# A change to a kernel

A Trainium2 kernel in Tile. Each change is traced through the code before it is run; then its result is given, and at the end why.

## The inputs

From the reference program:

~~~python
D_MODEL = 1024
BATCH = 1
SEQ = 512
DEPTH = 2
D_MIX = D_MODEL
ATT_HEADS = 8
ATT_HEAD_DIM = 64
ATT_WIDTH = ATT_HEADS * ATT_HEAD_DIM
MLSTM_HEADS = 4
MLSTM_HEAD_DIM = 128
MLSTM_WIDTH = MLSTM_HEADS * MLSTM_HEAD_DIM
Q_RANK = 256
N_IDX_HEADS = 8
IDX_DIM = 64
INDEX_TOPK = 256
Q_BLOCK = 128
MLSTM_CHUNK = 64
CONV_WIDTH = 4
FFN_HIDDEN = -(-8 * D_MODEL // (3 * 256)) * 256
ROPE_THETA = 10000.0
EPS = 1e-6
IN_SPLITS = (Q_RANK, ATT_WIDTH, ATT_WIDTH, IDX_DIM, N_IDX_HEADS,
             MLSTM_WIDTH, MLSTM_WIDTH, MLSTM_WIDTH, MLSTM_WIDTH, MLSTM_HEADS, MLSTM_HEADS)
IN_COLS = sum(IN_SPLITS)
HEAD_DIM = 64
NSA_HEADS = 8
NSA_KV_HEADS = 2
NSA_GROUP = NSA_HEADS // NSA_KV_HEADS
SB_HEADS = 8
CMP_BLOCK = 32
CMP_STRIDE = 16
SLC_BLOCK = 64
SLC_TOPK = 16
WINDOW = 512
WIN_QBLOCK = 128
SLC_QCHUNK = 64
SB_QBLOCK = 128
D_FF = 2816
CONV_WIDTH_2 = 3
RMS_EPS = 1e-6
NEG_INF = -1e30
FORCE_BONUS = 1e4
NSA_WIDTH = NSA_HEADS * HEAD_DIM
KV_WIDTH = NSA_KV_HEADS * HEAD_DIM
def setup_inputs(seed=0):
    out = dict(first_inputs(seed))
    for name, value in second_inputs(seed + 1).items():
        if name != "x":
            out[name + "_2"] = value
    return out
def setup_inputs(seed=0):
    import zlib
    import numpy as np
    out = dict(_drawn_inputs(seed))
    spreads = {}
    factors = {'conv_b': 8.0,
     'b_igate': 64.0,
     'mlstm_out_norm': 2.816,
     'ck_pe_2': 34.662,
     'ck_b1_2': 64.0,
     'cv_pe_2': 8.0,
     'cv_b1_2': 8.0,
     'g_post_mix_2': 2.807,
     'g_pre_ffn_2': 2.709,
     'conv_b_2': 5.125,
     'g_post_ffn_2': 3.806}
    for name, (base, spread) in spreads.items():
        noise = np.random.default_rng([zlib.crc32(name.encode()), seed]).standard_normal(out[name].shape)
        drawn = base * np.exp(spread * noise) if base else spread * noise
        out[name] = jnp.asarray(drawn.astype(out[name].dtype))
    for name, factor in factors.items():
        out[name] = (out[name] * factor).astype(out[name].dtype)
    return out
~~~

## The kernel

This version passes the check below. Parts that the changes do not touch are left out, as marked.

~~~python
import math
import numpy as np
import concourse.bass as bass
import concourse.tile as tile
from concourse import mybir
from concourse._compat import with_exitstack
from concourse.masks import make_identity
F32 = mybir.dt.float32
F32R = mybir.dt.float32r
I32 = mybir.dt.int32
AF = mybir.ActivationFunctionType
ALU = mybir.AluOpType
PSUM = bass.MemoryType.PSUM
DRAM = bass.MemoryType.DRAM
P = 128
T = 512
D = 1024
KT = D // P
FT = 22
NB = T // P
EPS = 1e-6
NEG = -1e30
UNITS = 73
RAW = 4
HL = 4
PJ = 2
LO2 = 0
PC = 1
PS1 = 0b1001
PS2 = 0b1100101
PO1 = 0b10101010101
PO2 = 0b10001010101
PF1 = 0b100001100110
PF2 = 0b101111100111
PD1 = 0b1010100110111
PD2 = 0b1010001010001
EARLY = 6
PAIRS = 4
PH1 = 128
PH2 = 144
PXM = 182
SA = 0
LA = 2
LAG = 3
LOA = 40
NO = 7
LB = 1
LC = 4
LD = 2
WIN = 0
KF = 3
KM = 1
KO = 2
KD = 1
ND = 5
NW = 100
SW = 57
NG = 0
LO1 = 1
TK = 15
GONE = -3.2e38
FUTURE = -2.0e38
MAGIC = 12582912.0
EXP, LN_EXP, SILU, GELU = 0, 6, 18, 11
TABLES = {AF.Ln: LN_EXP, AF.Exp: LN_EXP, AF.Silu: SILU, AF.Tanh: SILU, AF.Sin: SILU, AF.Gelu_apprx_tanh: GELU}
SERVES = {EXP: (AF.Exp, AF.Tanh), LN_EXP: (AF.Ln, AF.Exp), SILU: (AF.Silu, AF.Tanh, AF.Sin), GELU: (AF.Gelu_apprx_tanh, AF.Tanh)}
TWO_PI = 2.0 * math.pi
# ... lines 68 to 70 left out
PI_IN = 3.1415925
HALVES = (slice(0, 256), slice(256, 512))
FULL = slice(0, T)
# ... lines 74 to 81 left out
_n = 0
for _name, _w in (("mix_pre", 8), ("mix_post", 8), ("ffn_pre", 8), ("ffn_post", 8), ("cw", 132), ("cb", 44),
                  ("ckpe", 16), ("cvpe", 16), ("b1", 2)):
    B2[_name] = _n
    _n += _w
N2 = _n
T1 = {"up": (5, 24), "cv0": (-32.5, -7), "va": (16.5, 43.5), "ix1": (24.5, 25), "ix2": (16, 20.5), "ix3": (32, 49),
      "cv1": (17.5, 41.5), "cv2": (41.5, 42), "cv3": (42.5, 66.5), "tk1": (40.5, 61), "tk2": (30.5, 61),
      "tk3": (80, 95.5), "pj0": (46.5, 52.5), "pj1": (56.5, 80.5), "ml0": (40, 52.5), "ml1": (66.5, 83),
      "ml2": (62, 103.5), "ml3": (91.5, 120.5), "at": (78, 139.5, 2.5), "md": (89.5, 151.5)}
T2 = {"sv": (-3.5, 18.5), "cm": (12, 33.5), "q0": (21.5, 36.5), "q1": (36.5, 65), "ks": (24.5, 25),
      "kw": (21.5, 31.5), "va": (30, 45), "c0": (36.5, 47), "c1": (72, 85.5), "ns": (45, 155, 2),
      "sb": (158.5, 238, 0), "g0": (52, 142), "g1": (180.5, 222), "d0": (215, 251.5), "d1": (251.5, 284)}
MARKS = []
def steps(it, n):
    for _ in range(n):
        next(it, None)
        yield
def seq(*parts):
    for p in parts:
        yield from p
NET = []
def dbg(g):
    while g.gi_yieldfrom is not None and hasattr(g.gi_yieldfrom, "gi_code") and g.gi_code.co_name in ("seq",):
        g = g.gi_yieldfrom
    l = g.gi_frame.f_locals if g.gi_frame else {}
    NET[0].mark(g.gi_code.co_name + "".join(str(l[v]) for v in ("g", "t", "bi", "pr", "hd") if v in l and isinstance(l[v], int)))
def run(steps):
    while True:
        try:
            dbg(steps)
            next(steps)
        except StopIteration as e:
            return e.value
def weave(*threads):
    live = [[0, n, s] for s, n in threads]
    while live:
        t = min(live, key=lambda t: (t[0] + 0.5) / t[1])
        t[0] += 1
        try:
            dbg(t[2])
            next(t[2])
            yield
        except StopIteration:
            live.remove(t)
class Task:
    def __init__(self, gen, n, start, end, after=None):
        self.gen, self.n, self.start, self.end, self.after = gen, n, start, end, after or {}
        self.i, self.done = 0, False
    def due(self):
        return self.start + (self.i + 0.5) / self.n * (self.end - self.start)
    def ready(self):
        return all(t.done for t in self.after.get(self.i, ()))
    def step(self):
        self.i += 1
        try:
            dbg(self.gen)
            next(self.gen)
        except StopIteration:
            self.done = True
def timeline(*tasks):
    live = list(tasks)
    while live:
        t = min((t for t in live if t.ready()), key=Task.due)
        t.step()
        if t.done:
            live.remove(t)
class Net:
    def __init__(self, ctx, tc, A, out):
# ... lines 151 to 155 left out
        self.ahead = 90
# ... lines 157 to 163 left out
        pool = lambda name, **kw: ctx.enter_context(tc.tile_pool(name=name, bufs=1, **kw))
        self.cp = pool("const")
        self.wp = pool("weights")
        self.up = ctx.enter_context(tc.tile_pool(name="units", bufs=1, reuse_waits="tile"))
# ... lines 168 to 170 left out
        self.ident = self.cp.tile([P, P], F32, name="ident")
        make_identity(nc, self.ident)
        self.ones = self.cp.tile([P, P], F32, name="ones")
        nc.vector.memset(self.ones, 1.0)
        self.ones_r = self.cp.tile([P, P], F32R, name="ones_r")
        nc.scalar.activation(self.ones_r, self.ones, AF.Copy)
        self.eps = self.cp.tile([P, 1], F32, name="eps")
        nc.vector.memset(self.eps, EPS)
        self.cmask = self.cp.tile([P, T], F32, name="cmask")
# ... lines 180 to 182 left out
        self.tri = self.cp.tile([P, P], F32, name="tri")
        nc.gpsimd.memset(self.tri, 0.0)
        nc.gpsimd.affine_select(self.tri, self.tri, [[-1, P]], ALU.is_ge, NEG, base=0, channel_multiplier=1)
        self.x = [self.unit("x") for _ in range(KT)]
        for k in range(KT):
            nc.sync.dma_start(self.x[k], A["xT"][:, k, :])
    def mark(self, label):
        MARKS.append((int(self.nc.get_next_instruction_name().split("-")[1]), label))
    def nm(self, s):
        self.uid += 1
        return f"{s}_{self.uid}"
    def unit(self, s="u", dt=F32, shape=None):
        return self.up.tile(shape or [P, T], dt, tag="u", bufs=UNITS, name=self.nm(s))
    def half(self, s="hf", dt=F32):
        return self.unit(s, dt, [P, 256])
    def ps(self, s="ps"):
        if s == "pj" and PJ:
            return self.pp.tile([P, T], F32, tag="pj", bufs=PJ, name=self.nm(s))
        return self.pp.tile([P, T], F32, tag="ps", bufs=8 - PJ, name=self.nm(s))
    def split(self, src, hi, lo, lo_eng=None):
        self.nc.scalar.activation(hi, src, AF.Copy)
        (lo_eng or self.nc.vector).tensor_tensor(lo, src, hi.bitcast(F32), ALU.subtract)
    def load(self, src):
        n = src.shape[-1]
        raw = self.wp.tile([P, 1024], F32, tag="raw", bufs=RAW, name=self.nm("raw"))
        hi = self.wp.tile([P, 1024], F32R, tag="hi", bufs=HL, name=self.nm("whi"))
        lo = self.wp.tile([P, 1024], F32R, tag="lo", bufs=HL, name=self.nm("wlo"))
        with self.tc.high_priority(self.ahead):
            self.nc.sync.dma_start(raw[:, :n], src)
            nc_ = self.nc
            nc_.scalar.activation(hi[:, :n], raw[:, :n], AF.Copy)
        with self.tc.high_priority(self.ahead - LOA):
            (self.lo_eng or nc_.vector).tensor_tensor(lo[:, :n], raw[:, :n], hi[:, :n].bitcast(F32), ALU.subtract)
        return hi, lo
    def act(self, out, in_, func, **kw):
        at = TABLES[func] if self.tables is None or func not in SERVES[self.tables] else self.tables
        self.use(at)
        j = self.nc.scalar.activation(out, in_, func, **kw).ins
        self.behind(j, self.table_load)
        self.users.append(j.name)
    def sigmoid(self, out, in_):
        self.act(out, in_, AF.Exp, scale=-1.0)
        self.act(out, out, AF.Ln, bias=1.0)
        self.act(out, out, AF.Exp, scale=-1.0)
    def use(self, at):
        if at != self.tables:
            i = mybir.InstLoadActFuncSet(name=self.nc.get_next_instruction_name(), act_func_set_id=at, ins=[], outs=[])
            i = self.nc.scalar.add_instruction(i).ins
            for n in self.users:
                self.behind(i, n)
            self.tables, self.table_load, self.users = at, i.name, []
    def behind(self, inst, name):
        dep = mybir.DependencyInfo(mybir.DependencyClass.NoSync, mybir.DependencyReason.DATA)
        self.tc.add_manual_dep(inst, name, dep, reason="order of issue")
    def paced(self, j):
        self.pe.append(j.ins.name)
        if WIN and len(self.pe) > WIN:
            self.behind(j.ins, self.pe[-1 - WIN])
        return j
    def matmul(self, *args, **kw):
        return self.paced(self.nc.tensor.matmul(*args, **kw))
    def transpose(self, *args):
        return self.paced(self.nc.tensor.transpose(*args))
    def mm3(self, out, lh, ll, rh, rl, start, stop):
        mm = self.matmul
        first = mm(out, lh, rh, start=start, stop=False).ins
        mm(out, lh, rl, start=False, stop=False)
        mm(out, ll, rh, start=False, stop=stop)
        return first
    def fm(self, ps, w, off, act, cs, ks, first=True, last=True):
        hi, lo = w
        ah, al = act
        n = len(ks)
        for i, k in enumerate(ks):
            o = off + (k - min(ks)) * P
            c = slice(o, o + P)
            mm = self.mm3(ps[:, cs], hi[:, c], lo[:, c], ah(k, cs), al(k, cs), first and i == 0, last and i == n - 1)
            if i == 0 and self.fence:
                self.behind(mm, self.fence)
        self.last_fm = mm.name
    def ln_exp_rstd(self, ps, r, n):
        self.act(r, ps, AF.Ln, bias=self.eps[0:ps.shape[0]], scale=1.0 / n)
        self.act(r, r, AF.Exp, scale=-0.5)
    def fm_one(self, src, act, tag="pj"):
        ps = self.ps(tag)
        self.fm(ps, self.load(src), 0, act, FULL, range(KT))
        return ps
# ... lines 270 to 287 left out
    def norms(self, y, sqs, g, nxt, late):
        if nxt is None:
            steps = [lambda i=i: self.post_norm(HALVES[i], y, sqs, g, True) for i in range(2)]
            return {0: steps[0]}, steps[1], (None, None)
        h = self.new_h()
        post = [lambda i=i: self.post_norm(HALVES[i], y, sqs, g) for i in range(2)]
        pre = [lambda i=i: self.pre_norm(HALVES[i], *nxt, *h) for i in range(2)]
        self.pending = pre[1]
        if late == 0:
            return {0: lambda: (post[0](), pre[0]())}, post[1], h
        return {0: post[0], late: pre[0]}, post[1], h
    def fm_split(self, chunks, act, pool, more=None):
        tiles = [self.ps("pj" if i < PJ else "ps") for i, _ in enumerate(chunks)]
        begin = {LC if more is None else LD: self.pending}
        middle = {} if more is None else {0: lambda: run(steps(more, 4))}
        self.in_halves([(i, [src]) for i, src in enumerate(chunks)], KF if more is None else KM,
                       lambda i, ws, hs, _: self.fm(tiles[i], ws[0], 0, act, hs, range(KT)), pool,
                       begin, middle)
        return tiles
    def fm_fed(self, chunks, toks, n, act, feed):
        tiles = [self.ps("pj" if i < PJ else "ps") for i, _ in enumerate(chunks)]
        toks_ps = [self.ps("tk")[:, :n] for _ in range(NB)]
# ... lines 310 to 334 left out
            ps = self.ps("tk")
# ... lines 336 to 345 left out
    def tok(self, *args):
        run(self.tok_steps(*args))
    def pre_norm(self, hs, gs, sh, hh, hl):
        nc, x = self.nc, self.x
        ps = self.ps("nrm")
# ... lines 351 to 361 left out
        ts = []
# ... lines 363 to 384 left out
        ps = self.ps("nrm")
# ... lines 386 to 401 left out
        ss, last = self.unit("ssy"), self.unit("sql")
        def one(f, ws, cs, end):
            ps = self.ps("op")
            for i, ((ks, _), w) in enumerate(zip(chunks(f), ws)):
                self.fm(ps, w, 0, act, cs, ks, first=i == 0, last=i == len(ws) - 1)
            nc.scalar.activation(y(f, cs), ps[:, cs], AF.Copy)
            sq = ss if f == 0 else last if end else self.unit("sqy")
            nc.scalar.activation(sq[:, cs], ps[:, cs], AF.Square)
            if f and not end:
                nc.vector.tensor_tensor(ss[:, cs], ss[:, cs], sq[:, cs], ALU.add)
# ... lines 412 to 419 left out
    def spill(self):
        if self.xd is None:
            self.xd = self.A["xT"]
            return
        self.xd = self.dp.tile([P, KT, T], F32, tag="xd", bufs=2, name=self.nm("xd"))
        for k in range(KT):
            self.nc.sync.dma_start(self.xd[:, k, :], self.x[k])
    def unspill(self):
        self.x = [self.unit("x") for _ in range(KT)]
        for k in range(KT):
            self.nc.sync.dma_start(self.x[k], self.xd[:, k, :])
    def new_h(self):
        hh = [self.unit("hh", F32R) for _ in range(KT)]
        hl = [self.unit("hl", F32R) for _ in range(KT)]
        return hh, hl
    @staticmethod
    def acc(hh, hl):
        return (lambda k, cs: hh[k][:, cs]), (lambda k, cs: hl[k][:, cs])
    def rope_tables(self, pos):
        nc = self.nc
        cos = self.cp.tile([P, T], F32, tag="cos", name=self.nm("cos"))
        sin = self.cp.tile([P, T], F32, tag="sin", name=self.nm("sin"))
# ... lines 442 to 459 left out
        self.cos, self.sin = cos, sin
    def rope(self, pa, pb, n=P):
        nc = self.nc
        r = slice(0, n)
        t1, t2, t3, t4 = (self.unit("rp") for _ in range(4))
        nc.vector.tensor_tensor(t1[r], pa[r], self.cos[r], ALU.mult)
        nc.vector.tensor_tensor(t2[r], pb[r], self.sin[r], ALU.mult)
        nc.gpsimd.tensor_tensor(t1[r], t1[r], t2[r], ALU.subtract)
        nc.vector.tensor_tensor(t3[r], pb[r], self.cos[r], ALU.mult)
        nc.vector.tensor_tensor(t4[r], pa[r], self.sin[r], ALU.mult)
        nc.gpsimd.tensor_tensor(t3[r], t3[r], t4[r], ALU.add)
        return t1, t3
    def gather(self, o1, o2, i, odd):
        t = self.unit("gt")
        for q, o in enumerate((o1, o2)):
            r = 64 * odd + 32 * q
            self.nc.sync.dma_start(t[r:r + 32, :], o[32 * i:32 * i + 32, :])
        return t
    def q_stack(self, t, odd, scale=1.0):
        q = self.unit("qs", F32R)
        s, o = slice(64 * odd, 64 * odd + 64), slice(64 - 64 * odd, 128 - 64 * odd)
        self.nc.scalar.activation(q[s], t[s], AF.Copy, scale=scale)
        self.nc.vector.scalar_tensor_tensor(q[o], t[s], scale, q[s].bitcast(F32), ALU.mult, ALU.subtract)
        return q
    def k_stack(self, t, odd):
        k, kl = self.unit("ks", F32R), self.unit("kl", F32R)
        s, o = slice(64 * odd, 64 * odd + 64), slice(64 - 64 * odd, 128 - 64 * odd)
        self.nc.gpsimd.memset(kl[o].bitcast(F32), 0.0)
        self.nc.scalar.activation(k[s], t[s], AF.Copy)
        self.nc.scalar.activation(k[o], t[s], AF.Copy)
        self.nc.vector.tensor_tensor(kl[s], t[s], k[s].bitcast(F32), ALU.subtract)
        return k, kl
    def scores(self, ps, q, k, n, qs):
        mm = self.matmul
        mm(ps[:, :n], q[:, qs], k[0][:, :n], start=True, stop=False)
        mm(ps[:, :n], q[:, qs], k[1][:, :n], start=False, stop=True)
    def softmax(self, ps, n, mask, gate=None):
        nc = self.nc
        p = self.unit("p")
        st = self.sp.tile([P, 12], F32, tag="st", bufs=8, name=self.nm("st"))
        nc.vector.tensor_tensor_reduce(p[:, :n], ps[:, :n], mask, 1.0, 3.4e38, ALU.add, ALU.min, st[:, 0:1])
        self.act(p[:, :n], p[:, :n], AF.Exp, bias=st[:, 0:1], scale=-1.0, accum_out=st[:, 1:2])
        nc.vector.reciprocal(st[:, 2:3], st[:, 1:2])
        if gate is None:
            nc.vector.tensor_scalar(p[:, :n], p[:, :n], st[:, 2:3], None, ALU.mult)
        else:
            nc.vector.tensor_scalar(p[:, :n], p[:, :n], st[:, 2:3], gate, ALU.mult, ALU.mult)
        return p
    def mod_chunk(self, l, c):
        raw = self.wp.tile([P, 1024], F32, tag="raw", bufs=RAW, name=self.nm("wm"))
        self.nc.sync.dma_start(raw, self.A["w_mod"][l, c])
        self.nc.vector.tensor_tensor_reduce(raw, raw, self.cact, 1.0, 0.0, ALU.mult, ALU.add, self.mod[l][:, c:c + 1])
    def first(self, hh, hl):
        nc, mod, par = self.nc, self.mod[0], self.par[0]
        ps = self.ps("nrm")
# ... lines 515 to 521 left out
        for k in range(KT):
# ... lines 523 to 528 left out
            nc.vector.scalar_tensor_tensor(t, self.x[k], mod[:, 8 + k:9 + k], r, ALU.mult, ALU.mult)
            nc.scalar.activation(hh[k], t, AF.Identity, bias=sh)
            nc.scalar.activation(t, t, AF.Identity, bias=sh)
            nc.gpsimd.tensor_tensor(hl[k], t, hh[k].bitcast(F32), ALU.subtract)
            yield
    def modulation(self, l, groups):
        nc = self.nc
        par, mod = self.par, self.mod[l]
        for g in groups:
            for i in range(8):
                self.mod_chunk(l, g * 8 + i)
                yield
            s = slice(g * 8, g * 8 + 8)
            b = B1["b_mod"]
            nc.vector.tensor_tensor(mod[:, s], mod[:, s], par[l][:, b + g * 8:b + g * 8 + 8], ALU.add)
            gain = {1: "mix_pre", 2: "mix_post", 4: "ffn_pre", 5: "ffn_post"}.get(g)
            if gain:
                gc = par[l][:, B1[gain]:B1[gain] + 8]
                if g in (1, 4):
                    nc.vector.scalar_tensor_tensor(mod[:, s], mod[:, s], 1.0, gc, ALU.add, ALU.mult)
                else:
                    nc.vector.tensor_tensor(mod[:, s], mod[:, s], gc, ALU.mult)
    def modc(self, l, g):
        return self.mod[l][:, g * 8:g * 8 + 8]
    def mix1(self, l, h, nxt, feed=None):
        nc, A, tc = self.nc, self.A, self.tc
        par = self.par[l]
        W = A["w1_in"][l]
# ... lines 557 to 564 left out
        def vsteps(b, evict):
            for i in range(2):
                yield from self.tok_steps([(range(4), W[b + 2 * i]), (range(4, 8), W[b + 1 + 2 * i])], 256, act,
                                          lambda t, ps, i=i: evict(i, t, ps[:, :256]))
        def ev_vm(i, t, ps):
            nc.scalar.activation(vm[t][:, i * 256:i * 256 + 256], ps, AF.Copy)
        def ev_va(i, t, ps):
            nc.gpsimd.memset(cols4(i, t)[:, :, 1], 1.0)
            nc.scalar.activation(cols4(i, t)[:, :, 0::2], ps.rearrange("p (a b c) -> p a b c", a=2, b=2), AF.Copy)
        vms = [self.tok_steps([(range(4), W[23 + 2 * i]), (range(4, 8), W[24 + 2 * i])], 256, act,
                              lambda t, ps, i=i: ev_vm(i, t, ps[:, :256])) for i in range(2)]
        if feed is None:
            more = seq(*vms)
            pss = self.fm_split([W[0], W[1], W[2]], act, PS1, more)
            run(more)
        else:
            pss, tps = self.fm_fed([W[0], W[1], W[2]], [(range(4), W[23]), (range(4, 8), W[24])], 256, act, feed)
            for t in range(NB):
                ev_vm(0, t, tps[t])
            self.rope_tables(A["positions"])
# ... lines 585 to 588 left out
        for i in range(2):
            nc.scalar.activation(cq[i], pss[i], AF.Copy)
            nc.scalar.activation((ssq, sq2)[i], pss[i], AF.Square)
        ps = pss[2]
        iw = self.unit("iw")
        nc.scalar.activation(iw[0:12], ps[64:76], AF.Identity, bias=par[64:76, B1["b_if"]:B1["b_if"] + 1],
                             scale=par[64:76, B1["s_iw"]:B1["s_iw"] + 1])
        fg = self.unit("fg")
        nc.scalar.activation(fg[0:4], ps[96:100], AF.Identity, bias=par[96:100, B1["b_f"]:B1["b_f"] + 1])
        t1, t2, t3, t4 = (self.unit("rk") for _ in range(4))
        a, b, r = slice(0, 32), slice(32, 64), slice(0, 32)
        nc.vector.tensor_tensor(t1[r], ps[a], self.cos[a], ALU.mult)
        nc.vector.tensor_tensor(t2[r], ps[b], self.sin[b], ALU.mult)
        nc.vector.tensor_tensor(t1[r], t1[r], t2[r], ALU.subtract)
        nc.vector.tensor_tensor(t3[r], ps[b], self.cos[b], ALU.mult)
        nc.vector.tensor_tensor(t4[r], ps[a], self.sin[a], ALU.mult)
        nc.vector.tensor_tensor(t3[r], t3[r], t4[r], ALU.add)
        ki = self.unit("ki")
        for j in range(2):
            for q, o in enumerate((t1, t3)):
                nc.sync.dma_start(ki[64 * j + 32 * q:64 * j + 32 * q + 32, :], o[0:32])
        self.mark("1.gates")
        r4 = slice(0, 4)
        ga, gm, ge = self.unit("ga"), self.unit("gm"), self.unit("ge")
        nc.scalar.activation(ga[r4], fg[r4], AF.Abs)
        self.act(ga[r4], ga[r4], AF.Exp, scale=-1.0)
        self.act(ga[r4], ga[r4], AF.Ln, bias=1.0)
        nc.vector.scalar_tensor_tensor(ga[r4], fg[r4], 0.0, ga[r4], ALU.min, ALU.subtract)
        nc.vector.tensor_tensor_scan(fg[r4], ga[r4], ga[r4], 0.0, ALU.add, ALU.bypass)
        nc.vector.tensor_tensor(iw[r4], iw[r4], fg[r4], ALU.subtract)
# ... lines 619 to 621 left out
        rows = self.dp.tile([8, T], F32, tag="rows", bufs=2, name=self.nm("rows"))
        nc.sync.dma_start(rows[0:4], gm[r4])
        nc.sync.dma_start(rows[4:8], ge[r4])
        cols = self.sp.tile([P, NB, 12], F32, tag="cols", bufs=2, name=self.nm("cols"))
        pst = self.ps("tr")
        for t in range(NB):
            self.transpose(pst[:, t * 12:t * 12 + 12], iw[0:12, t * P:(t + 1) * P], self.ident[0:12, 0:12])
        nc.vector.tensor_copy(cols.rearrange("p a b -> p (a b)"), pst[:, 0:48])
        self.mark("1.latent")
        nc.vector.tensor_tensor(ssq, ssq, sq2, ALU.add)
        ps = self.ps("nrm")
        self.matmul(ps, self.ones, ssq, start=True, stop=True)
        rq = sq2
        self.ln_exp_rstd(ps, rq, 256)
        cqh = [self.unit("cqh", F32R) for _ in range(2)]
        cql = [self.unit("cql", F32R) for _ in range(2)]
        for i in range(2):
            nc.vector.scalar_tensor_tensor(cq[i], cq[i], pc("qlat", i), rq, ALU.mult, ALU.mult)
            self.split(cq[i], cqh[i], cql[i])
        cact = (lambda k, cs: cqh[k][:, cs]), (lambda k, cs: cql[k][:, cs])
        def pairs(o1, o2):
            ts = [self.unit("hp") for _ in range(2)]
            for i in range(4):
                for q, o in enumerate((o1, o2)):
                    r = 64 * (i % 2) + 32 * q
                    nc.sync.dma_start(ts[i // 2][r:r + 32, :], o[32 * i:32 * i + 32, :])
            return ts
        def up(w, g):
            pa, pb = self.ps("ua"), self.ps("ub")
            self.fm(pa, w, (4 * g) * P, cact, FULL, range(2))
            self.fm(pb, w, (4 * g + 2) * P, cact, FULL, range(2))
            return pairs(*self.rope(pa, pb))
        self.mark("1.upidx")
        qi = []
        def upidx():
            w = self.load(A["w1_up"][l, 1])
            for g in range(2):
                qi.extend(up(w, g))
                yield
        masks = {}
        def index(t):
            n = (t + 1) * P
            qs = slice(t * P, n)
            a = masks[t] = self.unit("ia")
            for hh in range(8):
                ps = self.ps("is")
                r = slice(64 * (hh % 2), 64 * (hh % 2) + 64)
                self.matmul(ps[:, :n], qi[hh // 2][r, qs], ki[r, :n], start=True, stop=True)
                w = cols[:, t, 4 + hh:5 + hh]
                if hh == 0:
                    nc.vector.tensor_scalar(a[:, :n], ps[:, :n], 0.0, w, ALU.max, ALU.mult)
                else:
                    rl = self.unit("rl")
                    nc.scalar.activation(rl[:, :n], ps[:, :n], AF.Relu)
                    nc.vector.scalar_tensor_tensor(a[:, :n], rl[:, :n], w, a[:, :n], ALU.mult, ALU.add)
                yield
            nc.gpsimd.affine_select(a[:, t * P:n], a[:, t * P:n], [[-1, P]], ALU.is_ge, FUTURE, base=0, channel_multiplier=1)
        def topk(t):
            n = (t + 1) * P
            a = masks[t]
            m8 = self.sp.tile([P, 8], F32, tag="m8", bufs=4, name=self.nm("m8"))
            for _ in range(16):
                nc.vector.max(m8, a[:, :n])
                nc.vector.match_replace(a[:, :n], m8, a[:, :n], GONE)
                yield
            nc.vector.tensor_scalar(a[:, :n], a[:, :n], 1.5 * FUTURE, NEG, ALU.is_ge, ALU.mult)
        qk, og, hm = {}, {}, {}
        def conv(hd):
            pair = []
            for i in range(2):
                pair.append(self.conv(self.fm_one(W[7 + 3 * hd + i], act), i, hd, pc))
                yield
            og[hd] = self.unit("og")
            self.act(og[hd], self.fm_one(W[7 + 3 * hd + 2], act), AF.Tanh, scale=0.5)
            qk[hd] = pair
            yield
        def mlstm(hd):
            hm[hd] = yield from self.mlstm_head(hd, qk[hd], vm, cols, rows, og[hd], pc)
        qa, ka = {}, {}
        probs, po, att = {}, {}, {}
        def attproj(g):
            qa[g] = up(self.load(A["w1_up"][l, 0]), g)
            yield
            pa = self.fm_one(W[3 + 2 * g], act)
            yield
            pb = self.fm_one(W[4 + 2 * g], act)
            ka[g] = pairs(*self.rope(pa, pb))
            yield
        def attend(hd):
            g, i = divmod(hd, 4)
            r = slice(64 * (i % 2), 64 * (i % 2) + 64)
            probs[hd] = []
            for t in range(NB):
                n = (t + 1) * P
                ps, p = self.ps("pj"), self.unit("p")
                st = self.sp.tile([P, 1], F32, tag="st1", bufs=8, name=self.nm("st"))
                self.matmul(ps[:, :n], qa[g][i // 2][r, t * P:n], ka[g][i // 2][r, :n], start=True, stop=True)
                nc.vector.tensor_tensor_reduce(p[:, :n], ps[:, :n], self.tri if t == 0 else masks[t][:, :n], -0.125, 3.4e38,
                                               ALU.add, ALU.min, st)
                yield
                self.act(p[:, :n], p[:, :n], AF.Exp, bias=st, scale=-1.0)
                probs[hd].append(p)
                yield
        def attout(hd):
            ps = self.ps("po")
            c = 192 * (hd // 2 % 2) + 64 * (hd % 2)
            for b in range(NB):
                q0 = b * P
                pt, pc_ = self.ps("pt"), self.unit("pt")
                for t in range(b, NB):
                    self.transpose(pt[:, t * P:(t + 1) * P], probs[hd][t][:, q0:q0 + P], self.ident)
                yield
                if b % PC:
                    nc.vector.tensor_copy(pc_[:, q0:], pt[:, q0:])
                else:
                    nc.scalar.activation(pc_[:, q0:], pt[:, q0:], AF.Copy)
                yield
                self.matmul(ps[:, q0:], va[hd // 4][b][:, c:c + P], pc_[:, q0:], start=b == 0, stop=b == NB - 1)
                yield
            if hd % 2 == 0:
                po[hd // 2] = self.unit("o"), self.unit("os")
            o, s2 = po[hd // 2]
            s = slice(64 * (hd % 2), 64 * (hd % 2) + 64)
            nc.scalar.activation(o[s], ps[s], AF.Copy)
            nc.scalar.activation(s2[s], ps[64 - s.start:128 - s.start], AF.Square)
            if hd % 2:
                att[hd // 2] = self.att_norm(o, s2, pc("attn_out", hd // 2))
        w = lambda name: self.T1[name]
        up_ = Task(upidx(), 2, *w("up"))
        cv = [Task(conv(hd), 3, *w(f"cv{hd}")) for hd in range(4)]
        va_ = Task(vsteps(19, ev_va), 8, *w("va"))
        ix = [Task(index(t), 8, *w(f"ix{t}"), {0: [up_]}) for t in (1, 2, 3)]
        tk = [Task(topk(t), 17, *w(f"tk{t}"), {0: [ix[t - 1]]}) for t in (1, 2, 3)]
        pj = [Task(attproj(g), 3, *w(f"pj{g}")) for g in range(2)]
        ml = [Task(mlstm(hd), 16, *w(f"ml{hd}"), {0: [cv[hd]]}) for hd in range(4)]
        s0, s1, ahead = w("at")
        d = (s1 - s0) / (8 + ahead)
        sc, at = [], []
        for hd in range(8):
            sc.append(Task(attend(hd), 8, s0 + d * hd, s0 + d * (hd + 1), {0: [pj[hd // 4]], 2: [tk[0]], 4: [tk[1]], 6: [tk[2]]}))
            at.append(Task(attout(hd), 13, s0 + d * (hd + ahead), s0 + d * (hd + ahead + 1), {0: [sc[hd], va_] + at[-1:]}))
        more = [Task(self.modulation(0, (2, 3, 4)), 24, *w("md"))] if l == 0 else []
        timeline(up_, va_, *cv, *ix, *tk, *pj, *ml, *sc, *at, *more)
        self.mark("1.out")
        self.lo_eng = nc.vector
        ch = [self.unit("ch", F32R) for _ in range(KT)]
        cl = [self.unit("cl", F32R) for _ in range(KT)]
        for k in (4, 5, 6, 7, 0, 1, 2, 3):
            self.split(att[k] if k < 4 else hm[k - 4], ch[k], cl[k])
        yt = [self.unit("y") for _ in range(KT)]
        cact2 = (lambda k, cs: ch[k][:, cs]), (lambda k, cs: cl[k][:, cs])
        return self.out_proj(lambda f: [((4, 5, 6, 7, 0, 1, 2, 3), A["w1_out"][l, f])], cact2, lambda k, cs: yt[k][:, cs],
                             self.modc(l, 2), nxt, PO1)
    def values_tiles(self):
        return [self.unit("vh", F32R) for _ in range(NB)], [self.unit("vl", F32R) for _ in range(NB)]
    def values_steps(self, v, chunks, act):
        for i, (a, b) in enumerate(chunks):
            c = slice(i * 256, i * 256 + 256)
            yield from self.tok_steps([(range(4), a), (range(4, 8), b)], 256, act,
                                      lambda t, ps, c=c: self.split(ps[:, :256], v[0][t][:, c], v[1][t][:, c]))
    def pv_steps(self, ptiles, v):
        nc = self.nc
        po = self.ps("po")
        for b in range(NB):
            q0 = b * P
            pt = self.ps("pt")
            for t in range(b, NB):
                self.transpose(pt[:, t * P:(t + 1) * P], ptiles[t][:, q0:q0 + P], self.ident)
            yield
            ph, pl = self.unit("ph", F32R), self.unit("pl", F32R)
            self.split(pt[:, q0:], ph[:, q0:], pl[:, q0:])
            yield
            vh, vl = v(b)
            self.mm3(po[:, q0:], vh, vl, ph[:, q0:], pl[:, q0:], b == 0, b == NB - 1)
            yield
        return po
    def pv(self, ptiles, v):
        return run(self.pv_steps(ptiles, v))
    def att_norm(self, o, s2, gain):
        nc = self.nc
        sq, r = self.unit("osq"), self.unit("or")
        nc.vector.tensor_tensor(sq, o, o, ALU.mult)
        ps = self.ps("nrm")
        self.matmul(ps, self.hones, sq, start=True, stop=True)
        nc.vector.scalar_tensor_tensor(r, s2, 64.0 * EPS, ps, ALU.mult, ALU.add)
        self.act(r, r, AF.Ln, scale=1.0 / 64)
        self.act(r, r, AF.Exp, scale=-0.5)
        nc.vector.scalar_tensor_tensor(o, o, gain, r, ALU.mult, ALU.mult)
        return o
    def conv(self, ps, i, hd, pc):
        nc = self.nc
        c = self.unit("cv")
        w = lambda j: pc("cw", (4 * i + hd) * 4 + j)
        nc.scalar.activation(c, ps, AF.Identity, bias=pc("cb", 4 * i + hd), scale=w(3))
        for j in (2, 1, 0):
            s = 3 - j
            nc.vector.scalar_tensor_tensor(c[:, s:], ps[:, :T - s], w(j), c[:, s:], ALU.mult, ALU.add)
        self.act(c, c, AF.Silu)
        return c
    def mlstm_head(self, hd, qk, vm, cols, rows, og, pc):
# ... lines 822 to 835 left out
            ps = self.ps("ms")
# ... lines 837 to 845 left out
        den = self.ps("den")
# ... lines 847 to 851 left out
        ps = self.ps("nrm")
        self.matmul(ps, self.ones, r, start=True, stop=True)
# ... lines 854 to 863 left out
        return o
    def ffn(self, h, up, evict, down, g, nxt, pool):
        nc, tc = self.nc, self.tc
        act = self.acc(*h)
        y = [self.unit("y") for _ in range(KT)]
        half = FT // 2
        res = None
# ... lines 871 to 893 left out
    def tick(self, n):
        for _ in range(n):
            next(self.back, None)
# ... lines 897 to 899 left out
        ss, last = self.unit("ssy"), self.unit("sql")
        def one(f, ws, cs, end):
            ps = self.ps("op")
            for i, ((ks, _), w) in enumerate(zip(chunks(f), ws)):
                self.fm(ps, w, 0, act, cs, ks, first=i == 0, last=i == 1)
            nc.vector.tensor_tensor(y[f][:, cs], y[f][:, cs], ps[:, cs], ALU.add)
            sq = ss if f == 0 else last if end else self.unit("sqy")
            nc.scalar.activation(sq[:, cs], y[f][:, cs], AF.Square)
            if f and not end:
                nc.vector.tensor_tensor(ss[:, cs], ss[:, cs], sq[:, cs], ALU.add)
# ... lines 910 to 916 left out
    def block1(self, upto=None):
# ... lines 918 to 920 left out
        for l in range(2):
            p = self.cp.tile([P, N1], F32, tag=f"par1_{l}", name=f"par1_{l}")
# ... lines 923 to 926 left out
            self.mod.append(self.cp.tile([P, 48], F32, tag=f"mod{l}", name=f"mod{l}"))
        self.par = par
        self.hones = self.cp.tile([P, P], F32, name="hones")
# ... lines 930 to 932 left out
        self.cact = self.cp.tile([P, D], F32, tag="shared", name="cact")
# ... lines 934 to 943 left out
            def evict(f, pg, pu):
                t = self.unit("sg")
                self.act(t, pg, AF.Silu)
                nc.vector.tensor_tensor(t, t, pu, ALU.mult)
                return t
# ... lines 949 to 956 left out
    def down_chunks(dn, f, part):
        o = part * 11 * P
        return [(range(0, 8), dn[f][:, o:o + 1024]), (range(8, 11), dn[f][:, o + 1024:o + 11 * P])]
    def par2c(self, l, name):
        return self.par2[l][:, B2[name]:B2[name] + 8]
    def mix2(self, l, h, nxt):
        nc, A, tc = self.nc, self.A, self.tc
        par = self.par2[l]
        W = A["w2_in"][l]
# ... lines 966 to 972 left out
        pss = self.fm_split([W[i] for i in range(4)], act, PS2, sb_values)
# ... lines 974 to 983 left out
        def queries(g):
            pa = self.fm_one(W[4 + 2 * g], act)
            yield
            pb = self.fm_one(W[5 + 2 * g], act)
            o1, o2 = self.rope(pa, pb)
            ts = [self.gather(o1, o2, i, g) for i in range(4)]
            yield
            qs[g] = []
            for t in ts:
                qs[g].append(self.q_stack(t, g, -0.125))
                yield
        qs, cmp, keys = {}, [], {}
        def compress():
            cmp.extend((yield from self.compress(l, kc, vc, pc)))
        def branch(br, o1, o2, i0):
            ts = [self.gather(o1, o2, i0 + g, g) for g in range(2)]
            yield
            keys[br] = []
            for g in range(2):
                keys[br].append(self.k_stack(ts[g], g))
                yield
        vv = [[self.unit("vv", F32R) for _ in range(2)] for _ in range(2)]
        gates = self.sp.tile([P, NB, 24], F32, tag="gates", bufs=1, name=self.nm("gates"))
        gf = gates.rearrange("p a b -> p (a b)")
        def ev_v(t, ps):
            hi, lo = (vv[i][t // 2][:, (t % 2) * 256:(t % 2) * 256 + 256] for i in range(2))
            self.split(ps[:, 0:256], hi, lo)
            self.act(gates[:, t, :], ps[:, 256:280], AF.Exp, scale=-1.0)
        def values():
            G = A["w2_vg"][l]
            yield from self.tok_steps([(range(0, 3), G[:, 0:840]), (range(3, 6), G[:, 840:1680]), (range(6, 8), G[:, 1680:2240])],
                                      280, act, ev_v)
            nc.vector.tensor_scalar(gf, gf, 1.0, None, ALU.add)
            nc.vector.reciprocal(gf, gf)
        oh = [self.unit("oh", F32R) for _ in range(4)]
        ol = [self.unit("ol", F32R) for _ in range(4)]
        probs, pcs, pos = {}, {}, {}
        def compressed(g):
            pcs[g] = yield from self.cmp_probs(qs[g], cmp[0][g], cmp[1][g], g, gates)
        def weights(g, t, bi):
# ... lines 1024 to 1026 left out
            st = self.sp.tile([P, 12], F32, tag="st", bufs=8, name=self.nm("st"))
# ... lines 1028 to 1031 left out
                    ps, p = self.ps("sc"), self.unit("p")
# ... lines 1033 to 1053 left out
        def outputs(g, t, bi):
            def block(srcs, vh, vl, first, last):
                pt = self.ps("pt")
                for i in range(4):
                    self.transpose(pt[:, i * P:(i + 1) * P], srcs[i], self.ident)
                yield
                ph, pl = self.unit("ph", F32R), self.unit("pl", F32R)
                self.split(pt, ph, pl)
                yield
                self.mm3(pos[g, t], vh, vl, ph, pl, first, last)
# ... lines 1064 to 1082 left out
        def sb_proj(pr):
            sbp[pr] = yield from self.sb_proj(pr, W, act)
        def sb_weights(pr):
            sbw[pr] = yield from self.sb_weights(*sbp[pr])
        def sb_out(pr):
            vs = slice(pr * P, pr * P + P)
            for j, s in ((0, slice(0, 64)), (1, slice(64, 128))):
                po = yield from self.pv_steps(sbw[pr][j], lambda b: (vsb[0][b][:, vs], vsb[1][b][:, vs]))
                self.split(po[s], sbh[pr][s], sbl[pr][s])
# ... lines 1092 to 1095 left out
        def gating(i):
            for f in range(KT):
                ps = self.fm_one(W[20 + f + 8 * i], act)
                t = gate[i, f] = self.unit("mg")
                self.sigmoid(t, ps)
                yield
        def gated(i):
            name, oa = (("w2_pn", oact), ("w2_ps", sact))[i]
            for f in range(KT):
                if f % 2 == 0:
                    pw[i] = self.load(A[name][l, f // 2])
                ps = self.ps("pj")
                self.fm(ps, pw[i], (f % 2) * 512, oa, FULL, range(4))
                nc.vector.tensor_tensor(gate[i, f], gate[i, f], ps, ALU.mult)
                yield
# ... lines 1111 to 1114 left out
        kt = [Task(branch("s", a1, a2, 2), 3, *w("ks")), Task(branch("w", c1, c2, 0), 3, *w("kw"))]
        vt = Task(values(), 5, *w("va"))
        ct = [Task(compressed(g), 5, *w(f"c{g}"), {0: [qt[g], cmt], 4: [vt]}) for g in range(2)]
        s0, s1, ahead = w("ns")
# ... lines 1119 to 1125 left out
        s0, s1, ahead = w("sb")
        d = (s1 - s0) / (4 + ahead)
        pt, st, bt = [], [], []
# ... lines 1129 to 1148 left out
    def compress(self, l, kc, vc, pc):
        nc, A = self.nc, self.A
        res = []
        for i, (src, w1n, w2n, pe) in enumerate(((kc, "ck_w1", "ck_w2", "ckpe"), (vc, "cv_w1", "cv_w2", "cvpe"))):
            w1 = self.wp.tile([P, 1024], F32, tag="raw", bufs=RAW, name=self.nm("w1"))
            nc.sync.dma_start(w1, A[w1n][l])
            w2 = self.sp.tile([64, 64], F32, tag="w2", bufs=2, name=self.nm("w2"))
# ... lines 1156 to 1168 left out
            z = self.sp.tile([64, 64], F32, tag="gz", bufs=2, name=self.nm("gz"))
            e = self.sp.tile([64, 64], F32, tag="ge", bufs=2, name=self.nm("ge"))
# ... lines 1171 to 1182 left out
            if i == 0:
                ps = self.ps("cmp")
                self.matmul(ps[0:64, 0:64], w2, z, start=True, stop=True)
                tmp = self.sp.tile([P, 64], F32, tag="kcf", bufs=1, name=self.nm("kcf"))
                for r in (slice(0, 64), slice(64, 128)):
                    nc.scalar.activation(tmp[r], ps[0:64, 0:64], AF.Copy)
                kh = self.sp.tile([P, 64], F32R, tag="kch", bufs=1, name=self.nm("kch"))
                kl = self.sp.tile([P, 64], F32R, tag="kcl", bufs=1, name=self.nm("kcl"))
# ... lines 1191 to 1197 left out
            else:
                hs, ls = [], []
                for g in range(2):
                    z4 = self.sp.tile([64, 4, 32], F32, tag="z4", bufs=2, name=self.nm("z4"))
# ... lines 1202 to 1204 left out
                    vh = self.sp.tile([P, P], F32R, tag="vch", bufs=2, name=self.nm("vch"))
                    vl = self.sp.tile([P, P], F32R, tag="vcl", bufs=2, name=self.nm("vcl"))
# ... lines 1207 to 1212 left out
    def cmp_probs(self, qs, kh, kl, g, gates):
        nc = self.nc
        ps = self.ps("cs")
# ... lines 1216 to 1223 left out
        st = self.sp.tile([P, 3, 16], F32, tag="cst", bufs=2, name=self.nm("cst"))
# ... lines 1225 to 1234 left out
        sc = st[:, 2].rearrange("p (t h) -> p t h", h=4)
# ... lines 1236 to 1242 left out
        ps = ps[:, :n]
# ... lines 1244 to 1257 left out
    def sb_proj(self, pr, W, act):
        res = []
        for i in range(2):
            ps = self.fm_one(W[8 + 4 * i + pr], act)
            hi, lo = self.unit("sbh", F32R), self.unit("sbl", F32R)
            sc = (0.125, 1.0)[i]
            self.nc.scalar.activation(hi, ps, AF.Copy, scale=sc)
            self.nc.vector.scalar_tensor_tensor(lo, ps, sc, hi.bitcast(F32), ALU.mult, ALU.subtract)
            res += [hi, lo]
            yield
        return res
# ... lines 1269 to 1290 left out
    def block2(self, h, upto=None):
        nc, A = self.nc, self.A
        pd = self.cp.tile([P, 1280], F32, tag="shared", name="pdiag")
# ... lines 1294 to 1300 left out
            def conv(ps, f, i):
                c = self.unit("cv")
                w = lambda j: par[:, B2["cw"] + (2 * f + i) * 3 + j:B2["cw"] + (2 * f + i) * 3 + j + 1]
                b = B2["cb"] + 2 * f + i
                nc.scalar.activation(c, ps, AF.Identity, bias=par[:, b:b + 1], scale=w(2))
                for j in (1, 0):
                    s = 2 - j
                    nc.vector.scalar_tensor_tensor(c[:, s:], ps[:, :T - s], w(j), c[:, s:], ALU.mult, ALU.add)
                return c
            def evict(f, pg, pu):
                g, u = conv(pg, f, 0), conv(pu, f, 1)
                self.act(g, g, AF.Gelu_apprx_tanh)
                nc.vector.tensor_tensor(g, g, u, ALU.mult)
                return g
# ... lines 1315 to 1320 left out
    def run(self, upto=None):
        nc, A = self.nc, self.A
        self.invf = self.cp.tile([P, 1], F32, name="invf")
        nc.sync.dma_start(self.invf, A["invf"])
        self.par2 = []
        for l in range(2):
            p = self.cp.tile([P, N2], F32, tag=f"par2_{l}", name=f"par2_{l}")
# ... lines 1328 to 1336 left out
def tile_two_block_net(ctx, tc, A, out, upto=None):
    Net(ctx, tc, A, out).run(upto)
def _cols(w, cols):
    cols = np.asarray(cols)
    got = np.zeros((w.shape[0], len(cols)), w.dtype)
    got[:, cols >= 0] = w[:, cols[cols >= 0]]
    return got
def _fm(w):
    k, f = w.shape
    return np.ascontiguousarray(w.reshape(k // P, P, f // P, P).transpose(2, 1, 0, 3)).reshape(f // P, P, k)
def _tok(w):
    k, n = w.shape
    return np.ascontiguousarray(w.reshape(k // P, P, n).transpose(1, 0, 2)).reshape(P, -1)
def _vec(v):
    return v.reshape(-1, P).T
def _half_cols(base, heads):
    a = [base + 64 * h + r for h in heads for r in range(32)]
    return a, [c + 32 for c in a]
def _pack(I):
# ... lines 1356 to 1361 left out
    out["invf"] = np.tile((10000.0 ** (-np.arange(32) / 32.0)).astype(np.float32), 4)[:, None]
    out["w_mod"] = np.stack([_tmod(f["w_mod"][l]) for l in range(2)])
    def r(a, b):
        return list(range(a, b))
# ... lines 1366 to 1395 left out
        def put(name, v):
            par[l][:v.shape[0], B1[name]:B1[name] + v.shape[1]] = v
# ... lines 1398 to 1408 left out
    w2, vg = [], []
# ... lines 1410 to 1414 left out
        four = [kv(0, 0), kv(0, 1), kv(2, 0), kv(2, 1)]
# ... lines 1416 to 1441 left out
        def put2(name, v):
            par[l][:v.shape[0], B2[name]:B2[name] + v.shape[1]] = v
# ... lines 1444 to 1453 left out
def _tmod(w):
    return np.ascontiguousarray(w.T).reshape(-1, P, w.shape[0])
def kernel(**inputs):
# ... lines 1457 to 1461 left out
    A = {k[3:-5]: nc.dram_tensor(k, v.shape, mybir.dt.from_np(v.dtype), kind="ExternalInput").ap() for k, v in arrays.items()}
    out = nc.dram_tensor("out_0_dram", (P, KT, T), F32, kind="ExternalOutput").ap()
# ... lines 1464 to 1469 left out
~~~

## The check

Each version is built for the chip and then run in the instruction-level simulator with its race detector on. The run must end, and the outputs must be finite and agree with the reference within bounds. A version can fail by a data race, a semaphore race, a deadlock, NaN or inf, wrong values, a read of memory that it has not written, or a refusal by the build. The simulator fills memory that was never written with NaN and refuses most reads of bytes that still belong to an earlier tile. Tile gives a tile its slot at its first write; tiles of one tag take their slots in the order in which the code first writes them, while other ready work may be reordered; a deadlock over slots is found when the kernel is built.

## Change 1, to the kernel above

~~~diff
--- before.py
+++ after.py
@@ -493,6 +493,25 @@
         mm = self.matmul
         mm(ps[:, :n], q[:, qs], k[0][:, :n], start=True, stop=False)
         mm(ps[:, :n], q[:, qs], k[1][:, :n], start=False, stop=True)
+    def halves(self, o1, o2):
+        res = []
+        for o in (o1, o2):
+            res.append((self.unit("rh", F32R), self.unit("rl", F32R)))
+            self.split(o, *res[-1])
+        return res
+    def four(self, tag, q, k, n, qs):
+        pss = [self.ps(tag) for _ in range(4)]
+        last = None
+        for h in range(2):
+            for a, b in ((0, 0), (0, 1), (1, 0)):
+                for i in range(4):
+                    r = slice(32 * i, 32 * i + 32)
+                    j = self.matmul(pss[i][:, :n], q[h][a][r, qs], k[h][b][r, :n], start=h + a + b == 0, stop=h == 1 and a == 1,
+                                    tile_position=(32 * i, 0)).ins
+                    if last:
+                        self.behind(j, last)
+                    last = j.name
+        return pss
     def softmax(self, ps, n, mask, gate=None):
         nc = self.nc
         p = self.unit("p")
@@ -603,10 +622,13 @@
         nc.vector.tensor_tensor(t3[r], ps[b], self.cos[b], ALU.mult)
         nc.vector.tensor_tensor(t4[r], ps[a], self.sin[a], ALU.mult)
         nc.vector.tensor_tensor(t3[r], t3[r], t4[r], ALU.add)
-        ki = self.unit("ki")
-        for j in range(2):
-            for q, o in enumerate((t1, t3)):
-                nc.sync.dma_start(ki[64 * j + 32 * q:64 * j + 32 * q + 32, :], o[0:32])
+        ki = []
+        for o in (t1, t3):
+            ki.append([self.unit("ki", F32R) for _ in range(2)])
+            self.split(o[r], ki[-1][0][r], ki[-1][1][r])
+            for kt in ki[-1]:
+                for i in range(1, 4):
+                    nc.sync.dma_start(kt[32 * i:32 * i + 32, :].bitcast(F32), kt[r].bitcast(F32))
         self.mark("1.gates")
         r4 = slice(0, 4)
         ga, gm, ge = self.unit("ga"), self.unit("gm"), self.unit("ge")
@@ -639,24 +661,17 @@
             nc.vector.scalar_tensor_tensor(cq[i], cq[i], pc("qlat", i), rq, ALU.mult, ALU.mult)
             self.split(cq[i], cqh[i], cql[i])
         cact = (lambda k, cs: cqh[k][:, cs]), (lambda k, cs: cql[k][:, cs])
-        def pairs(o1, o2):
-            ts = [self.unit("hp") for _ in range(2)]
-            for i in range(4):
-                for q, o in enumerate((o1, o2)):
-                    r = 64 * (i % 2) + 32 * q
-                    nc.sync.dma_start(ts[i // 2][r:r + 32, :], o[32 * i:32 * i + 32, :])
-            return ts
         def up(w, g):
             pa, pb = self.ps("ua"), self.ps("ub")
             self.fm(pa, w, (4 * g) * P, cact, FULL, range(2))
             self.fm(pb, w, (4 * g + 2) * P, cact, FULL, range(2))
-            return pairs(*self.rope(pa, pb))
+            return self.halves(*self.rope(pa, pb))
         self.mark("1.upidx")
         qi = []
         def upidx():
             w = self.load(A["w1_up"][l, 1])
             for g in range(2):
-                qi.extend(up(w, g))
+                qi.append(up(w, g))
                 yield
         masks = {}
         def index(t):
@@ -664,9 +679,9 @@
             qs = slice(t * P, n)
             a = masks[t] = self.unit("ia")
             for hh in range(8):
-                ps = self.ps("is")
-                r = slice(64 * (hh % 2), 64 * (hh % 2) + 64)
-                self.matmul(ps[:, :n], qi[hh // 2][r, qs], ki[r, :n], start=True, stop=True)
+                if hh % 4 == 0:
+                    pss = self.four("is", qi[hh // 4], ki, n, qs)
+                ps = pss[hh % 4]
                 w = cols[:, t, 4 + hh:5 + hh]
                 if hh == 0:
                     nc.vector.tensor_scalar(a[:, :n], ps[:, :n], 0.0, w, ALU.max, ALU.mult)
@@ -705,22 +720,23 @@
             pa = self.fm_one(W[3 + 2 * g], act)
             yield
             pb = self.fm_one(W[4 + 2 * g], act)
-            ka[g] = pairs(*self.rope(pa, pb))
-            yield
-        def attend(hd):
-            g, i = divmod(hd, 4)
-            r = slice(64 * (i % 2), 64 * (i % 2) + 64)
-            probs[hd] = []
-            for t in range(NB):
-                n = (t + 1) * P
-                ps, p = self.ps("pj"), self.unit("p")
+            ka[g] = self.halves(*self.rope(pa, pb))
+            yield
+        def attend(g, t):
+            n = (t + 1) * P
+            pss = self.four("pj", qa[g], ka[g], n, slice(t * P, n))
+            mask = self.tri if t == 0 else masks[t][:, :n]
+            ps_st = []
+            for i in range(4):
+                p = self.unit("p")
                 st = self.sp.tile([P, 1], F32, tag="st1", bufs=8, name=self.nm("st"))
-                self.matmul(ps[:, :n], qa[g][i // 2][r, t * P:n], ka[g][i // 2][r, :n], start=True, stop=True)
-                nc.vector.tensor_tensor_reduce(p[:, :n], ps[:, :n], self.tri if t == 0 else masks[t][:, :n], -0.125, 3.4e38,
-                                               ALU.add, ALU.min, st)
-                yield
+                nc.vector.tensor_tensor_reduce(p[:, :n], pss[i][:, :n], mask, -0.125, 3.4e38, ALU.add, ALU.min, st)
+                ps_st.append((p, st))
+                yield
+            for i in range(4):
+                p, st = ps_st[i]
                 self.act(p[:, :n], p[:, :n], AF.Exp, bias=st, scale=-1.0)
-                probs[hd].append(p)
+                probs.setdefault(4 * g + i, []).append(p)
                 yield
         def attout(hd):
             ps = self.ps("po")
@@ -757,9 +773,11 @@
         s0, s1, ahead = w("at")
         d = (s1 - s0) / (8 + ahead)
         sc, at = [], []
+        for i in range(8):
+            g, t = divmod(i, 4)
+            sc.append(Task(attend(g, t), 8, s0 + d * i, s0 + d * (i + 1), {0: [pj[g]] + ([tk[t - 1]] if t else []) + sc[-1:]}))
         for hd in range(8):
-            sc.append(Task(attend(hd), 8, s0 + d * hd, s0 + d * (hd + 1), {0: [pj[hd // 4]], 2: [tk[0]], 4: [tk[1]], 6: [tk[2]]}))
-            at.append(Task(attout(hd), 13, s0 + d * (hd + ahead), s0 + d * (hd + ahead + 1), {0: [sc[hd], va_] + at[-1:]}))
+            at.append(Task(attout(hd), 13, s0 + d * (hd + ahead), s0 + d * (hd + ahead + 1), {0: [sc[hd // 4 * 4 + 3], va_] + at[-1:]}))
         more = [Task(self.modulation(0, (2, 3, 4)), 24, *w("md"))] if l == 0 else []
         timeline(up_, va_, *cv, *ix, *tk, *pj, *ml, *sc, *at, *more)
         self.mark("1.out")
~~~

### Trace

1. The diff, hunk by hunk.
 - `halves` is new: it splits two rope outputs into F32R pairs from tag `u` (four units).
 - `four(tag, q, k, n, qs)` is new: four PSUM tiles of the given tag, 24 matmuls with `tile_position=(32 * i, 0)`, chained by `behind`.
 - `ki` changes from one F32 unit to two pairs of F32R units. Partitions 0:32 are written by `split`, 32:128 by six DMAs per pair.
 - `pairs` is removed. `up` returns `halves`, and `qi` holds one entry per group.
 - `index` calls `four("is", ...)` at hh 0 and 4.
 - `attproj` and `attend(g, t)`: `four("pj", ...)`, then four reductions into `p`/`st1`, then four Exps.
 - The tasks: `sc` becomes eight (g, t) tasks in a chain, and `at` waits on `sc[hd // 4 * 4 + 3]`.

2. `halves`. `self.unit("rh", F32R)` gives [128, 512]. `split` has ScalarE write hi as F32R, and VectorE subtracts `hi.bitcast(F32)` from src into lo. Each of the two inputs starts at partition 0, so they share a quadrant. All 128 partitions are written. `up` stores the result as `[(hi, lo), (hi, lo)]`, indexed `q[h][a]` in `four`: h picks rope half o1 or o2, a picks hi or lo. The types agree.

3. Layout. Is the dot product still over the right 64 rows? The old code moved `o[32*i:32*i+32]` of both o1 and o2 into head i. Head i therefore sits in rows 32i..32i+31 of each half. `four` uses `r = slice(32 * i, 32 * i + 32)` on both halves and adds over h, which gives 32 + 32 = 64 terms. For `ki`, t1 and t3 rows 0:32 are shared by all heads and copied to rows 32, 64 and 96. i=3 reads 96:128, written by the DMA with i=3. The source `kt[r]` and the destination do not overlap, and both are viewed as F32, so there is no cast on the sync queue. Tile tracks split to DMA to matmul. This closes.

4. Flags in `four`. The order of (h, a, b) is (0,0,0), (0,0,1), (0,1,0), (1,0,0), (1,0,1), (1,1,0). `start=h + a + b == 0` holds only for the first. `stop=h == 1 and a == 1` holds only for the last. Per head that is one start, four middle matmuls and one stop, each head in its own tile. The tiles take one bank each ([P, T] F32 is 2 KiB per partition), so one start cannot clear another head's bits. The PSUM page of the Trainium skill warns about different row tiles writing one bank at the same time. Here pss[0..3] would have to be four different banks, which the tile allocation provides for live tiles.

5. Operand legality. Each row tile starts at partition 0, 32, 64 or 96 for both operands, and the output starts at partition 0, so position (32i, 0) matches as the TensorE page requires. The stationary operand has 128 columns and the moving one n ≤ 512. No refusal is seen from these lines.

6. Slots for `index`. `self.ps("is")` goes to tag `ps` with `bufs=8 - PJ` = 6. Four live tiles fit: the first writes come at (0,0,0) for i = 0..3, and the readers follow as hh 0..3. The second call at hh=4 wants four more, while up to two of the six slots are unused and the first four have all been consumed in code order before it. Whether a `po`, `den` or `tk` tile held across yields by another task leaves four free depends partly on left-out lines (tok_steps, mlstm_head). That stays undecided.

7. Slots for `attend`. `four("pj", ...)` calls `self.ps("pj")` four times. In `ps`: `if s == "pj" and PJ: return self.pp.tile(..., tag="pj", bufs=PJ, ...)`, with `PJ = 2`. So four tiles share two banks. Can two of them be finished before the other two start? Trip (0,0,0): i=0 first-writes pss[0] in slot A and i=1 first-writes pss[1] in slot B. i=2 first-writes pss[2] and needs A or B free. Slot A is released only after all accessors of pss[0]: the matmuls (0,0,1) through (1,1,0) with i=0, and then the `tensor_tensor_reduce` reading `pss[0][:, :n]`.

8. Could the scheduler reorder and run the pss[0] matmuls early? `self.behind(j, last)` makes every matmul depend on the one before it. Matmul number 5 (h=0, a=0, b=1, i=0) comes behind number 4 (i=3), which comes behind number 3 (i=2), and number 3 waits for a slot. The closing matmul on pss[0] is number 21. Its reader needs number 21, 21 needs 3, and 3 needs the slot that the reader frees. That is a closed cycle. For B it is the same: pss[1] closes at number 22. The NoSync class of the dependency does not loosen the order of issue on one queue.

9. Is this path reached on every run? `sc` holds `attend(g, t)` for i = 0..7 in each `mix1`, and the first, `attend(0, 0)`, needs only `pj[0]`. Nothing reassigns PJ in the printed lines, and `fm_split` and `fm_fed` use the same PJ to limit themselves to two `pj` tiles. n plays no part, since each tile takes a whole bank. The old `attend` held one `pj` tile per step, so two slots sufficed.

10. The remaining places. `st1` has bufs=8 and each `attend` takes four, read by the four Exps of the same task, with `sc` chained, so this closes. `probs.setdefault(4 * g + i, [])` receives t = 0..3 in order because of `sc[-1:]`. `attout(hd)` waits for sc[3] or sc[7], so `probs[hd][t]` exists. `masks[t]` for t ≥ 1 is guarded by `tk[t - 1]`, and t = 0 uses `self.tri`.

11. Tag `u` with 73 slots: each `up` now keeps four units instead of two, `ki` four instead of one, and 16 `p` tiles pile up for a group before its first `attout`. The total cannot be formed with mlstm_head and lines 557 to 564 left out. An overflow would be a slot deadlock as well, the same class.

12. Weighing. The layout, flags and mask order hold up, and no operand is refused on printed lines. The four-tile round robin over a two-slot `pj` tag cannot proceed on any schedule. It is met while the kernel is built, before any value or race could be seen. The `ps` and `u` pressure is only possible and would end the same way. The forecast is that the build finds a deadlock over the `pj` slots.

Verdict before the run: it deadlocks (chance of passing: 3 in 100).

### Result

The version deadlocked.

~~~text
DeadlockException: Deadlock detected!
Tile gz_4102_22981 (needed by I-22983, InstMemset from kernel.py::1189) is waiting for a slot of tag 'gz' of pool 'small' (bufs=2); all of that tag's slots are held by gz_2640_14558, gz_2678_14738.
Tile kcl_4107_23000 (needed by I-23001, InstMemset from kernel.py::1209) is waiting for a slot of tag 'kcl' of pool 'small' (bufs=1); all of that tag's slots are held by kcl_2645_14577.
Tile pdiag_13905 (needed by I-13906, InstMemset from kernel.py::1312) is waiting for a slot of tag 'shared' of pool 'const' (bufs=1); all of that tag's slots are held by cact_127.
Tile w2_4097_22927 (needed by I-22928, InstDMACopy from kernel.py::1174) is waiting for a slot of tag 'w2' of pool 'small' (bufs=2); all of that tag's slots are held by w2_2635_14504, w2_2653_14625.
Tile pj_386_2285 (needed by I-2289, InstMatmult from kernel.py::243) is waiting for a slot of tag 'pj' of pool 'psum' (bufs=2); all of that tag's slots are held by pj_384_2283, pj_385_2284.
Tile whi_698_3588 (needed by I-3591, InstActivation from kernel.py::213) is waiting for a slot of tag 'hi' of pool 'weights' (bufs=4); all of that tag's slots are held by whi_655_3418, whi_683_3483, whi_688_3518, whi_693_3553.
Tile raw_748_3874 (needed by I-3877, InstDMACopy from kernel.py::211) is waiting for a slot of tag 'raw' of pool 'weights' (bufs=4); all of that tag's slots are held by raw_697_3587, raw_702_3622, raw_707_3657, raw_712_3692.
If the tiles on a line above must be live at the same time, raise bufs= for their tag or give some of them another tag.
  line 1482, in kernel: with _tile.TileContext(nc) as tc:
~~~

## Trying a fix

Steps 7 and 8 found it: `pj_386` at I-2289 is `pss[2]`, while `pj_384` and `pj_385` hold both `pj` slots. With the chain as it is, a repair must supply four banks at once; drawing `pss[2]` and `pss[3]` from the six `ps` slots, as `fm_split` does, keeps four row tiles.

~~~diff
--- before.py
+++ after.py
@@ -501,5 +501,5 @@
         return res
     def four(self, tag, q, k, n, qs):
-        pss = [self.ps(tag) for _ in range(4)]
+        pss = [self.ps(tag if i < PJ else "ps") for i in range(4)]
         last = None
         for h in range(2):
~~~

Each `attend` now takes both `pj` slots and two of six `ps` slots, so its 24 chained matmuls can finish and the reductions free all four; `index` still takes four `ps` slots. The new risk is `po`, `pt` and the mLSTM tiles leaving fewer than two. Behind the first fault may stand too many live `u` tiles (`qa` and `ka` grew from 8 to 16 units) or index scores whose split products alter the top-k choice. Passing looks somewhat likelier than not. Chance of passing: 62 in 100.

The patched version passed the check.

The run confirms that two `pj` and two `ps` slots serve each `attend`, and that the tiles of `index`, still on `ps`, and the 73 units suffice. The split products kept the values within bounds. The patch cures the fault and keeps all four row tiles. Four banks at once are needed only because the chain starts all four tiles before it closes any: an order that closes two tiles before it starts the other two would break the cycle over the `pj` slots as well. It gives up two `ps` banks that `attout` and `mlstm_head` also draw on. The patched version was not run on a chip. The printed lines show no other place to mend.

## Why change 1 failed

The deciding rule is that tiles which must be live together need as many slots as there are tiles, counted in the tag that `ps` resolves their name to: for `pj` that is `bufs=PJ`. The chain made by `self.behind(j, last)` requires all four first writes before any tile's last product. Before the change each step of `attend` filled one `pj` tile with one closed matmul and read it at once, so no tile's last product waited on a later tile's first write.

On a chip. The build stops while the instructions are being ordered, so no program exists and nothing reaches a chip.

The trace in hindsight. Steps 7 and 8 decided it: 24 matmuls, six for each tile, with matmul 3 ahead of 21 and 22.

The doubts of steps 6 and 11, which rested on left-out lines, did not come true. The patched version keeps `UNITS = 73` and leaves `index` on the six-slot `ps` tag, and it passes. The layout, flags and operands of steps 3 to 5 hold in that run too.

To carry over. When a change orders the writers of several tiles of one tag so that no tile can be finished before all have been started, as a round robin does, compare the number of tiles with the `bufs` that the tag's name really resolves to, and find which instruction frees the first slot.
